# A change to a kernel

A Trainium2 kernel in raw Bass. Each change is traced through the code before it is run; then its result is given, and at the end why.

## The inputs

From the reference program:

~~~python
D_MODEL = 2048
BATCH = 1
SEQ = 256
DEPTH = 2
PLE_DIM = 256
N_MIXERS = 2
RET_HEADS = 8
RET_QK_DIM = D_MODEL // RET_HEADS
RET_V_DIM = 2 * D_MODEL // RET_HEADS
RET_PROJ = 2 * RET_HEADS * RET_QK_DIM + 2 * RET_HEADS * RET_V_DIM
RET_CHUNK = 128
ROPE_BASE = 10000.0
POOL_WIDTH = 2 * D_MODEL
POOL_WINDOWS = (2, 4, 8, 16)
POOL_GROUPS = len(POOL_WINDOWS)
POOL_GROUP_DIM = POOL_WIDTH // POOL_GROUPS
N_RET_LAYERS = (DEPTH + 1) // 2
N_POOL_LAYERS = DEPTH // 2
NORM_EPS = 1e-6
GN_EPS = 1e-5
kernel_name = "retnet_pool_interleaved_hybrid"
_drawn_inputs = setup_inputs
def setup_inputs(seed: int = 0) -> dict:
    key = jax.random.key(seed)
    ks = jax.random.split(key, 16)
    nrm = jax.random.normal
    f32 = jnp.float32
    x = nrm(ks[0], (BATCH, SEQ, D_MODEL), f32)
    p = nrm(ks[1], (DEPTH, BATCH, SEQ, PLE_DIM), f32)
    ret_norm = 1.0 + 0.02 * nrm(ks[2], (N_RET_LAYERS, D_MODEL), f32)
    ret_w_in = nrm(ks[3], (N_RET_LAYERS, D_MODEL, RET_PROJ), f32) * D_MODEL ** -0.5
    ret_w_out = nrm(ks[4], (N_RET_LAYERS, RET_HEADS * RET_V_DIM, D_MODEL), f32) * (RET_HEADS * RET_V_DIM) ** -0.5
    pool_norm = 1.0 + 0.02 * nrm(ks[5], (N_POOL_LAYERS, D_MODEL), f32)
    pool_w_in = nrm(ks[6], (N_POOL_LAYERS, D_MODEL, 2 * POOL_WIDTH), f32) * D_MODEL ** -0.5
    pool_w_group = nrm(ks[7], (N_POOL_LAYERS, POOL_GROUPS, POOL_GROUP_DIM, POOL_GROUP_DIM), f32) * POOL_GROUP_DIM ** -0.5
    pool_scale = 1.0 + 0.1 * nrm(ks[8], (N_POOL_LAYERS, POOL_WIDTH), f32)
    pool_w_out = nrm(ks[9], (N_POOL_LAYERS, POOL_WIDTH, D_MODEL), f32) * POOL_WIDTH ** -0.5
    ple_norm = 1.0 + 0.02 * nrm(ks[10], (DEPTH, D_MODEL), f32)
    ple_w_gate = nrm(ks[11], (DEPTH, D_MODEL, D_MODEL), f32) * D_MODEL ** -0.5
    ple_w_proj = nrm(ks[12], (DEPTH, PLE_DIM, D_MODEL), f32) * PLE_DIM ** -0.5
    final_norm = 1.0 + 0.02 * nrm(ks[13], (D_MODEL,), f32)
    return {"x": x, "p": p, "ret_norm": ret_norm, "ret_w_in": ret_w_in, "ret_w_out": ret_w_out,
            "pool_norm": pool_norm, "pool_w_in": pool_w_in, "pool_w_group": pool_w_group,
            "pool_scale": pool_scale, "pool_w_out": pool_w_out, "ple_norm": ple_norm,
            "ple_w_gate": ple_w_gate, "ple_w_proj": ple_w_proj, "final_norm": final_norm}
def setup_inputs(seed=0):
    import zlib
    import numpy as np
    out = dict(_drawn_inputs(seed))
    spreads = {}
    factors = {'ret_norm': 2.847, 'pool_norm': 5.36, 'ple_norm': 50.847, 'final_norm': 7.686}
    for name, (base, spread) in spreads.items():
        noise = np.random.default_rng([zlib.crc32(name.encode()), seed]).standard_normal(out[name].shape)
        drawn = base * np.exp(spread * noise) if base else spread * noise
        out[name] = __import__('jax').numpy.asarray(drawn.astype(out[name].dtype))
    for name, factor in factors.items():
        out[name] = (out[name] * factor).astype(out[name].dtype)
    return out
~~~

## The kernel

This version passes the check below. Parts that the changes do not touch are left out, as marked.

~~~python
from contextlib import ExitStack
import concourse.bass as bass
from concourse import mybir
F32 = mybir.dt.float32
F32R = mybir.dt.float32r
I32 = mybir.dt.int32
U16 = mybir.dt.uint16
ALU = mybir.AluOpType
ACT = mybir.ActivationFunctionType
AX = mybir.AxisListType
P = 128
D = 2048
TT = 2
SEQ = TT * P
COL = 512
NC = D // COL
KD = D // P
HEADS = 8
DK = D // HEADS
WINDOWS = (2, 4, 8, 16)
GROUPS = len(WINDOWS)
GDIM = 2 * D // GROUPS
KG = GDIM // P
# ... lines 24 to 26 left out
UNIT = 2
# ... lines 28 to 30 left out
KD_U = KD // UNIT
RO_U = COL // P // UNIT
PO_U = KG // UNIT
HEAD_U = 3 * KD_U + NC * RO_U
GROUP_U = 4 * KD_U + 2 * PO_U + NC * PO_U
EMB_U = NC
GATE_U = NC * KD_U
RET0 = 0
RET1 = 3 * KD_U
CLOSE_A = RET1 + (HEADS - 1) * HEAD_U
POOL0 = CLOSE_A + EMB_U + NC * RO_U + GATE_U
POOL1 = POOL0 + 4 * KD_U + 2 * PO_U
CLOSE_B = POOL1 + (GROUPS - 1) * GROUP_U
UNITS = CLOSE_B + EMB_U + NC * PO_U + GATE_U
PIECES = UNITS * UNIT // PIECE
STAGES = 5
MAGIC = 0x5F3759DF
NEWTON = 3
LAST = ((0, 0, COL, "C"), (1, 0, COL, "C"))
RS_STEPS = 3 + 3 * NEWTON
HEAD_STEPS = 3 + RS_STEPS
O_RET = (HEADS - 2) * NC
WARM = 18
PAD = WINDOWS[-1] // 2
WINDOW_STEPS = 5
U_FIRST = (KD_U + 3, 2 * KD_U + 3)
U_LATER = (2 * KD_U - 2, 3 * KD_U - 2)
# ... lines 58 to 71 stand in the diff
    def __init__(self, eng, sem):
        self.eng, self.sem, self.n, self.base = eng, sem, 0, 0
    def mark(self, ins):
        ins.then_inc(self.sem, 1)
        self.n += 1
    def wait(self):
        self.eng.wait_ge(self.sem, self.base + self.n)
def trunk(nc, stream, first0, first1, x, xT, pT, gains, pool_scale, final_gain, rope, decay, wider, counts, ident, out):
    with ExitStack() as ctx:
        def sb(name, shape, dt):
            return ctx.enter_context(nc.sbuf_tensor(name, shape, dt))
        def sem(name):
            return ctx.enter_context(nc.semaphore(name))
        idn = sb("idn", [P, P], F32)
        gain = sb("gain", [P, STAGES - 1, KD], F32)
        pscale = sb("pscale", [P, GROUPS * KG], F32)
# ... lines 88 to 99 left out
        sb("line_pad", [P, (-nc.sbuf_base % LINE) // 32 * 8], F32)
        w_raw = sb("w_raw", [P, RAW, PIECE * COL], F32)
        w_hi = sb("w_hi", [P, RING, UNIT * COL], F32R)
        w_lo = sb("w_lo", [P, RING, UNIT * COL], F32R)
        xa_hi = sb("xa_hi", [P, KD, SEQ], F32R)
        xa_lo = sb("xa_lo", [P, KD, SEQ], F32R)
        oT0 = nc.sbuf_base
        oT_hi = sb("oT_hi", [P, KG, SEQ], F32R)
        oT_lo = sb("oT_lo", [P, KG, SEQ], F32R)
        h = sb("h", [P, TT, D], F32)
        emb0 = nc.sbuf_base
        emb = sb("emb", [P, TT, D], F32)
        def turn_buffers(name, a, b, c):
            return (nc.alloc_sbuf_tensor_at("halves" + name, [P, TT, 2, COL], U16, offset=a),
                    nc.alloc_sbuf_tensor_at("halvesT" + name, [P, 2 * COL // P, SEQ], U16, offset=b),
# ... lines 115 to 122 stand in the diff
        arena0 = nc.sbuf_base
        assert arena0 % LINE == 0
        sb("arena", [P, ARENA_KB * 256], F32)
        def at(name, kb, shape, dt):
            return nc.alloc_sbuf_tensor_at(name, shape, dt, offset=arena0 + kb * 1024)
        ropec = at("ropec", 0, [P, TT, DK], F32)
        ropes = at("ropes", 4, [P, TT, DK], F32)
        dec = at("dec", 8, [P, HEADS, SEQ], F32)
        qk = at("qk", 16, [P, TT, COL], F32)
        qk2 = at("qk2", 20, [P, TT, COL], F32)
        pr = at("pr", 20, [P, SEQ + P], F32)
        pr_hi = at("pr_hi", 22, [P, SEQ + P], F32R)
        qkT_hi = at("qkT_hi", 24, [P, 4, SEQ], F32R)
        qkT_lo = at("qkT_lo", 28, [P, 4, SEQ], F32R)
# ... lines 137 to 139 left out
        first = nc.alloc_sbuf_tensor_at("first", [P, KD + UNIT * (SEQ + COL)], F32, offset=emb0 + 8192)
# ... lines 141 to 144 left out
            return slice(k0 * SEQ, k1 * SEQ)
        yn = at("yn", 40, [P, TT, COL], F32)
        pr_lo = at("pr_lo", 44, [P, SEQ + P], F32R)
        xb_hi = at("xb_hi", 0, [P, KD, SEQ], F32R)
        xb_lo = at("xb_lo", 16, [P, KD, SEQ], F32R)
        u = at("u", 0, [P, TT, COL], F32)
        uT = at("uT", 4, [P, 4, SEQ], F32)
        dT_hi = at("dT_hi", 8, [P, KG, SEQ], F32R)
        dT_lo = at("dT_lo", 16, [P, KG, SEQ], F32R)
        gm = at("gm", 24, [P, 2, TT, COL], F32)
        sums = [nc.alloc_sbuf_tensor_at(f"sums{i}", [P, 4, PAD + SEQ], F32,
                                        offset=arena0 + 32 * 1024 + i * 4 * (PAD + SEQ) * 4) for i in range(2)]
        d_tmp = sums[0][:, :, PAD:]
        wide = at("wide", 43, [P, GROUPS * (GROUPS - 1)], F32)
# ... lines 159 to 165 stand in the diff
        first_landed = [sem(f"first_landed{b}") for b in range(UNIT)]
        xT_landed = [sem(f"xT_landed{c}") for c in range(NC)]
        first_hi = sem("first_hi")
        first_lo = sem("first_lo")
        x0_hi = sem("x0_hi")
        x0_ready = sem("x0_ready")
        zero_ready = sem("zero_ready")
        gain_landed = sem("gain_landed")
        x_landed = [sem(f"x_landed{c}") for c in range(NC)]
        p_landed = sem("p_landed")
        rope_landed = sem("rope_landed")
        dec_landed = sem("dec_landed")
        idn_landed = sem("idn_landed")
        pscale_landed = sem("pscale_landed")
# ... lines 180 to 189 left out
        xT_ready = sem("xT_ready")
# ... lines 191 to 199 left out
        halvesT_landed = sem("halvesT_landed")
# ... lines 201 to 219 left out
        d_scaled = sem("d_scaled")
        d_hi_ready = sem("d_hi_ready")
        d_ready = sem("d_ready")
        psig_ready = sem("psig_ready")
        pg_ready = sem("pg_ready")
        m_ready = sem("m_ready")
        mT_done = sem("mT_done")
        mT_hi = sem("mT_hi")
        mT_ready = sem("mT_ready")
        fin_ready = sem("fin_ready")
        out_v = sem("out_v")
        out_a = sem("out_a")
        tile_done = sem("tile_done")
        z_tile = sem("z_tile")
        ssq_tile = sem("ssq_tile")
        rs_tile = sem("rs_tile")
        fin_tile = sem("fin_tile")
        h_tile = sem("h_tile")
        dve_step = sem("dve_step")
        block = ctx.enter_context(nc.Block())
        @block.sync
        def _(sp):
            def x_chunk(c):
                sp.dma_start(h[:, :, c * COL:(c + 1) * COL],
                             x[:, c * COL:(c + 1) * COL].rearrange("(t p) d -> p t d", p=P)).then_inc(x_landed[c], 16)
            def piece(s):
                sp.dma_start(w_raw[:, s, :], stream[s, :, :]).then_inc(w_landed[s], 16)
            sp.dma_start(first[:, 0:KD + SEQ + COL], first0).then_inc(first_landed[0], 16)
            sp.dma_start(w_raw[:, 0, UNIT * COL:], stream[0, :, UNIT * COL:]).then_inc(w_landed[0], 16)
            def xT_part(c):
                cols = x_cols(4 * c, 4 * c + 4)
                sp.dma_start(xT_raw[:, cols], xT[:, cols]).then_inc(xT_landed[c], 16)
            rounds = stream.rearrange("(i s) p n -> i s p n", s=RAW)
            def next_round(i, s):
                sp.wait_ge(lo_ready, i * (2 * RAW) + (2 * s + 2 - 2 * RAW))
                sp.dma_start(w_raw[:, s, :], rounds[i, s, :, :]).then_inc(w_landed[s], 16)
            piece(1)
            xT_part(1)
            x_chunk(0)
            piece(2)
            x_chunk(1)
            piece(3)
            xT_part(2)
            x_chunk(2)
            next_round(1, 0)
            x_chunk(3)
            xT_part(3)
            next_round(1, 1)
            sp.dma_start(ropec[:], rope[0]).then_inc(rope_landed, 16)
            sp.dma_start(ropes[:], rope[1]).then_inc(rope_landed, 16)
            next_round(1, 2)
            next_round(1, 3)
            def transpose_halves(bufs):
                for t in range(TT):
                    sp.dma_start_transpose(bufs[1][:, :, t * P:(t + 1) * P],
                                           bufs[0][:, t, :, :].rearrange("p two n -> p (two n)")).then_inc(halvesT_landed, 16)
            def pieces(u0, u1, loop, n, turns, bufs):
                for q in range(u0 // 2, u1 // 2):
                    for j, u in enumerate(turns):
                        if u == 2 * q - u0:
                            sp.wait_ge(halves_ready, n + (2 * j + 2))
                            sp.sem_inc(turn_begun, 1)
                            transpose_halves(bufs[j])
                    next_round(loop + q // RAW, q % RAW)
# ... lines 284 to 296 stand in the diff
            sp.wait_ge(out_v, 3)
            sp.wait_ge(out_a, 3)
            sp.dma_start(out[P:, 0:2 * COL], emb[:, 1, 0:2 * COL]).then_inc(stored, 16)
            sp.wait_ge(out_v, 4)
            sp.dma_start(out[P:, 3 * COL:], emb[:, 1, 3 * COL:]).then_inc(stored, 16)
            sp.wait_ge(stored, 4 * 16)
        @block.gpsimd
        def _(pool):
            pool.wait_ge(xT_landed[NC - 1], 16)
            pool.dma_start(idn[:], ident).then_inc(idn_landed, 16)
            pool.dma_start(gain[:], gains).then_inc(gain_landed, 16)
            pool.dma_start(pscale[:], pool_scale).then_inc(pscale_landed, 16)
            pool.wait_ge(rope_landed, 32)
            pool.dma_start(dec[:], decay).then_inc(dec_landed, 16)
# ... lines 311 to 317 left out
        def _(pe):
# ... lines 319 to 325 left out
                    pe.matmul(acc[pair][t][:, 0:n], xh, wl, start=False, stop=False)
                    mm = pe.matmul(acc[pair][t][:, 0:n], xl, wh, start=False, stop=last and b == UNIT - 1)
                return mm
            def unit(u, base, pair, hi, lo, k0, first, last, seg=0):
                pe.wait_ge(lo_ready, base + (u + 1))
                for t in range(TT):
                    mm = products(t, (seg + u) % RING, pair, hi, lo, k0, first, last)
                mm.then_inc(unit_used, 1)
            def transpose4(src, tiles):
                for j in range(4):
                    for t in range(TT):
                        mm = pe.transpose(side[j // 2][:, (j % 2) * SEQ + t * P:(j % 2) * SEQ + (t + 1) * P],
                                          src(t)[:, tiles + j * P:tiles + (j + 1) * P], idn[:])
# ... lines 339 to 350 stand in the diff
                transpose4(lambda t: yn[:, t, :], 0).then_inc(yT_done, 1)
            def qk_transposes(hd):
                pe.wait_ge(qk_ready, hd + 1)
                transpose4(lambda t: qk[:, t, :], 0).then_inc(qkT_done, 1)
            def scores(hd):
                pe.wait_ge(qkT_ready, hd + 1)
                for keys, queries, o in ((slice(0, P), slice(0, SEQ), 0), (slice(P, SEQ), slice(P, SEQ), SEQ)):
                    for j in range(2):
                        st = side[0][:, o:o + queries.stop - queries.start]
                        kh, kl = qkT_hi[:, 2 + j, keys], qkT_lo[:, 2 + j, keys]
                        qh, ql = qkT_hi[:, j, queries], qkT_lo[:, j, queries]
                        pe.matmul(st, kh, qh, start=j == 0, stop=False)
                        pe.matmul(st, kh, ql, start=False, stop=False)
# ... lines 364 to 390 left out
            def first_head():
                first_units()
                for u, (pair, k) in enumerate(FIRST):
# ... lines 394 to 435 left out
            def group(g, base, first, seg):
                o = 0 if first else NC * PO_U
# ... lines 438 to 440 left out
                for k in range(KD_U):
                    if first and k % 2 == 0:
                        pe.wait_ge(xT_ready, NC + k // 2 + 1)
                    unit(k, base, "A", xa_hi, xa_lo, k * UNIT, k == 0, k == KD_U - 1, seg)
                    if first and k == 1:
                        h_transposes(2, NC - 1)
# ... lines 447 to 452 left out
                if not first:
                    pe.wait_ge(m_ready, n2)
                    pe.wait_ge(mT_ready, n2)
                    for c in range(NC):
# ... lines 457 to 462 left out
                        for k in range(PO_U):
                            unit(2 * KD_U + c * PO_U + k, base, "BACB"[c], oT_hi, oT_lo, k * UNIT, k == 0,
                                 k == PO_U - 1, seg)
# ... lines 466 to 479 left out
                for k in range(PO_U):
                    unit(4 * KD_U + o + k, base, "A", dT_hi, dT_lo, k * UNIT, k == 0, k == PO_U - 1, seg)
                if not first:
                    pe.wait_ge(o_read, g * NC + (O_RET + NC))
                for k in range(PO_U):
                    unit(4 * KD_U + PO_U + o + k, base, "B", dT_hi, dT_lo, k * UNIT, k == 0, k == PO_U - 1, seg)
            def close(layer, base, seg, ou):
                for c in range(EMB_U):
# ... lines 488 to 513 left out
                last = EMB_U + NC * ou + GATE_U
                if layer == 1:
                    last -= RING
                for u in range(EMB_U, last):
                    c, k = divmod(u - EMB_U, ou)
                    z, kz = divmod(u - EMB_U - NC * ou, KD_U)
                    if c < NC:
                        if k == 0 and c in (1, 2):
                            pe.wait_ge(e_read, z0 + c + 2)
                        if k == 0 and c == 3:
                            pe.wait_ge(h_ready, h0 + 1)
                        unit(u, base, "BACB"[c], oT_hi, oT_lo, k * UNIT, k == 0, k == ou - 1, seg)
                    else:
                        if kz == 0 and z < 3:
                            pe.wait_ge(h_ready, h0 + z + 2)
                        if kz == 0 and z == 3:
                            pe.wait_ge(z_read, z0 + 2)
                        if z == 0 and kz % 2 == 0:
                            pe.wait_ge(xT_ready, NC * (2 * layer) + kz // 2 + 1)
                        unit(u, base, "ACBC"[z], xb_hi, xb_lo, kz * UNIT, kz == 0, kz == KD_U - 1, seg)
# ... lines 534 to 539 stand in the diff
            first_head()
            with pe.Fori(1, HEADS) as hd:
                head(hd, hd * HEAD_U + (RET1 - HEAD_U))
            close(0, CLOSE_A, CLOSE_A % RING, RO_U)
            group(0, POOL0, True, POOL0 % RING)
            with pe.Fori(1, GROUPS) as g:
                group(g, g * GROUP_U + (POOL1 - GROUP_U), False, POOL1 % RING)
            close(1, CLOSE_B, CLOSE_B % RING, PO_U)
            for i, (t, a, n, pair) in enumerate(LAST):
                for k in range(KD_U - RING, KD_U):
                    if i == 0:
                        pe.wait_ge(lo_ready, UNITS - KD_U + k + 1)
                    mm = products(t, (UNITS - KD_U + k) % RING, pair, xb_hi, xb_lo, k * UNIT, False, k == KD_U - 1, a, n)
                mm.then_inc(tile_done, 1)
        @block.scalar
        def _(act):
# ... lines 556 to 564 left out
            def squares(stage, c):
                if stage * NC + c:
                    act.wait_ge(ssq_ready, stage * NC + c)
                if stage == 0:
                    act.wait_ge(x_landed[c], 16)
                for t in range(TT):
                    sq = act.activation(junk[:, t, :], h[:, t, c * COL:(c + 1) * COL],
                                        ACT.Square, accum_out=ssq[:, stage, t, c:c + 1])
                sq.then_inc(ssq_ready, 1)
            def stream_hi(stage, c):
                hi = xb_hi if stage % 2 else xa_hi
                if (stage, c) in BY_PE:
                    act.wait_ge(hT_done, BY_PE.index((stage, c)) + 1)
                for j in range(4):
# ... lines 579 to 585 stand in the diff
            def x0_hi_part(k):
                act.wait_ge(xT_landed[k // 4], 16)
                if k == UNIT:
                    act.wait_ge(x0_ready, UNIT)
                act.activation(xa_hi[:, k, :], xT_raw[:, x_cols(k, k + 1)], ACT.Copy, scale=gain0[:, k:k + 1]).then_inc(x0_hi, 1)
            def first_units_hi():
                for u in range(2):
                    for b in range(UNIT):
                        if u == 0:
                            act.wait_ge(first_landed[b], 16)
                        if u == 1 and b == 0:
                            act.wait_ge(w_landed[0], 16)
                        i = u * UNIT + b
                        act.copy(w_hi[:, u, b * COL:(b + 1) * COL], w_first[b] if u == 0 else w_raw[:, 0, i * COL:(i + 1) * COL]
                                 ).then_inc((first_hi, hi_ready)[b], 1)
            def v_hi_part(hd, done):
                act.wait_ge(unit_used, done)
                for t in range(TT):
                    act.activation(v_hi[:, t, :], acc["C"][t][:], ACT.Copy, scale=rs[:, 0, t:t + 1]).then_inc(v_hi_ready, 1)
            def pr_hi_part(hd):
                act.wait_ge(pr_whole, hd + 1)
                act.copy(pr_hi[:], pr[:]).then_inc(pr_hi_ready, 1)
            def halves_of(src, bufs):
                for t in range(TT):
                    act.copy(bufs[0][:, t, :, :], src[:, t, :].bitcast(U16).rearrange("p (n two) -> p two n", two=2)
                             ).then_inc(halves_ready, 1)
            def words_of(n, bufs, dst):
                act.wait_ge(halvesT_landed, n * (16 * TT) + 16 * TT)
                for i in range(2):
                    act.copy(dst[:].bitcast(U16).rearrange("p k (n two) -> p two k n", two=2)[:, i, :, :],
# ... lines 616 to 624 stand in the diff
                act.wait_ge(words_ready, turn * 2 + 2)
                stream_hi(stage, c)
            def qk_halves(hd):
                act.wait_ge(qk_ready, hd + 1)
                halves_of(qk, in_emb)
            def qk_words(hd):
                act.wait_ge(yT_ready, hd)
                words_of(hd * 2 - 1, in_emb, words)
                act.wait_ge(words_ready, hd * 4)
                for b in range(2):
                    act.copy(qkT_hi[:, 2 * b:2 * b + 2, :], words[:, 2 * b:2 * b + 2, :]).then_inc(qkT_hi_ready, 1)
            def y_halves(hd):
                act.wait_ge(y_gated, hd + 1)
                halves_of(yn, in_emb)
            def y_words(hd):
                act.wait_ge(qkT_ready, hd + 1)
                words_of(hd * 2, in_emb, words)
# ... lines 642 to 677 left out
            def u_halves(n):
                act.wait_ge(u_ready, n + 1)
                halves_of(u, in_emb)
            def uT_part(n, turn):
                if not (isinstance(n, int) and n == 0):
                    act.wait_ge(d_scaled, n)
                words_of(turn, in_emb, uT)
            def m_halves(n, c):
                act.wait_ge(m_ready, n + 1)
                halves_of(gm[:, c, :, :], in_emb)
            def m_words(n, k0, c, turn):
                if c:
                    act.wait_ge(mT_ready, n)
                words_of(turn, in_emb, words)
                act.wait_ge(words_ready, turn * 2 + 2)
# ... lines 693 to 738 left out
                        qkT_hi_part(hd)
                    if u == (2 * KD_U + o if not first else 20):
                        pr_hi_part(hd)
                    if u == 2 * KD_U + 2:
                        if first:
                            act.wait_ge(rs_ready, 1)
                        v_hi_part(hd, base + 2 * KD_U)
            def group(g, base, first, seg, landings):
                o = 0 if first else NC * PO_U
                n2 = g * 2
                turn = POOL_TURNS if first else POOL_TURNS - 2 + g * 4
                turns = U_FIRST if first else U_LATER
                for u in range(4 * KD_U + 2 * PO_U + o):
                    split_hi(u, base, seg, landings)
# ... lines 753 to 761 stand in the diff
                    if not first and u == KD_U - 2:
                        m_words(n2 - 2, g * KG - KG, 0, turn)
                        m_halves(n2 - 1, 1)
                    if not first and u == 2 * KD_U - 3:
                        m_words(n2 - 1, g * KG - KG // 2, 1, turn + 1)
                    if u == KD_U + 2:
                        if first:
                            act.wait_ge(rs_ready, 3)
                        u_part(n2, "A", base + KD_U)
                    if u == 2 * KD_U + 2:
                        u_part(n2 + 1, "C", base + 2 * KD_U)
                    for i, at_u in enumerate(turns):
                        if u == at_u:
                            u_halves(n2 + i)
                        if u == at_u + LANDING:
                            uT_part(n2 + i, turn + (i if first else i + 2))
                        if u == at_u + LANDING + WINDOW_STEPS + 1:
# ... lines 779 to 783 left out
            def close(layer, base, ou):
                seg = base % (2 * RAW)
                turn0 = (TURNS, CLOSE_TURNS)[layer]
                for u in range(EMB_U + NC * ou + GATE_U):
                    split_hi(u, base, seg, landed(base))
                    if u == 3 and layer == 1:
                        m_hi_part(2 * GROUPS - 2, (GROUPS - 1) * KG, 0)
                    if u == 2 and layer == 0:
                        g_sigmoid(HEADS - 1, base)
                    if u == 5:
                        if layer == 0:
                            y_hi_part(HEADS - 1)
                        else:
                            m_hi_part(2 * GROUPS - 1, (GROUPS - 1) * KG + KG // 2, 1)
# ... lines 798 to 806 stand in the diff
                            if c == 0:
# ... lines 808 to 818 stand in the diff
            act.activation(warm[:], junk[:, 0, 0:1], ACT.Sigmoid)
            head(0, RET0, True, landed(0))
            with act.Fori(1, HEADS) as hd:
                head(hd, hd * HEAD_U + (RET1 - HEAD_U), False,
                     lambda u: hd * (HEAD_U // 8 * 16) + ((RET1 - HEAD_U + u) // 8 + 1) * 16)
            act.wait_ge(gain_landed, 16)
            close(0, CLOSE_A, RO_U)
            act.wait_ge(pscale_landed, 16)
            group(0, POOL0, True, POOL0 % 8, landed(POOL0))
            with act.Fori(1, GROUPS) as g:
                group(g, g * GROUP_U + (POOL1 - GROUP_U), False, POOL1 % 8,
                      lambda u: g * (GROUP_U // 8 * 16) + ((POOL1 - GROUP_U + u) // 8 + 1) * 16)
            close(1, CLOSE_B, PO_U)
# ... lines 832 to 858 left out
        def _(dve):
# ... lines 860 to 865 left out
            def rsqrt(dst, src, scale, eps):
                w = dst.shape[-1]
                nx, nt, ni = (a[:, 0:w] for a in (nx2, nt2, ni2))
                own.mark(dve.tensor_scalar(nx, src, scale, eps, ALU.mult, ALU.add))
# ... lines 870 to 872 left out
                own.mark(dve.tensor_scalar(dst.bitcast(I32), ni, -1, MAGIC, ALU.mult, ALU.add))
                own.wait()
                for i in range(NEWTON):
                    own.mark(dve.scalar_tensor_tensor(out=nt, in0=dst, scalar=-0.5, in1=nx, op0=ALU.mult, op1=ALU.mult))
                    own.wait()
                    own.mark(dve.tensor_tensor(nt, nt, dst, ALU.mult))
                    own.wait()
                    ins = dve.scalar_tensor_tensor(out=dst, in0=nt, scalar=1.5, in1=dst, op0=ALU.add, op1=ALU.mult)
                    if i < NEWTON - 1:
                        own.mark(ins)
                        own.wait()
                return ins
            def row_scale(stage):
                dve.wait_ge(ssq_ready, NC * (stage + 1))
                own.mark(dve.tensor_reduce(rstd[:], ssq[:, stage, :, :], AX.X, ALU.add))
                own.wait()
                rsqrt(rs[:, stage, :], rstd[:], 1.0 / D, NORM_EPS).then_inc(rs_ready, 1)
                dve.wait_ge(rs_ready, stage + 1)
            def stream_lo(stage, c):
                hi, lo = (xb_hi, xb_lo) if stage % 2 else (xa_hi, xa_lo)
                for j in range(4):
                    k = 4 * c + j
                    if j % 2 == 0:
# ... lines 896 to 902 stand in the diff
                ins.then_inc(xT_ready, 1)
            def x0_lo_part(k):
                dve.wait_ge(x0_hi, k + 1)
                dve.scalar_tensor_tensor(out=xa_lo[:, k, :], in0=x_first[k] if k < UNIT else xT_raw[:, x_cols(k, k + 1)], scalar=gain0[:, k:k + 1],
                                         in1=xa_hi[:, k, :].bitcast(F32), op0=ALU.mult, op1=ALU.subtract
                                         ).then_inc(x0_ready, 1)
            def first_units_lo():
                for u in range(2):
                    for b in range(UNIT):
                        if u == 0:
                            dve.wait_ge(first_landed[b], 16)
                            dve.tensor_scalar(xa_hi[:, b, :], x_first[b], gain0[:, b:b + 1], None, ALU.mult).then_inc(x0_hi, 1)
                            x0_lo_part(b)
# ... lines 916 to 921 left out
            def rotate(hd, done):
                dve.wait_ge(unit_used, done)
                for t in range(TT):
                    heads = acc["A"][t][:].rearrange("p (two d) -> p two d", d=DK)
                    dve.scalar_tensor_tensor(out=qk[:, t, :].rearrange("p (two d) -> p two d", d=DK), in0=heads,
# ... lines 927 to 929 left out
                    swapped = acc["A"][t][:].rearrange("p (h i two) -> p h i two", two=2, i=DK // 2)[:, :, :, ::-1]
                    ins = dve.scalar_tensor_tensor(
                        out=qk2[:, t, :].rearrange("p (h i two) -> p h i two", two=2, i=DK // 2), in0=swapped,
                        scalar=rs[:, 0, t:t + 1],
                        in1=ropes[:, t, :].rearrange("p (i two) -> p i two", two=2).unsqueeze(1)
# ... lines 935 to 1000 left out
            def window_step(g, n, i, turn):
                a, b = sums[(i + 1) % 2], sums[i % 2]
                core = slice(PAD, PAD + SEQ)
                if i == 0:
                    dve.wait_ge(words_ready, turn * 2 + 2)
# ... lines 1006 to 1083 left out
                            dve.wait_ge(dec_landed, 16)
                        decay_scores(hd)
                    if u == (2 * KD_U + o + 1 if not first else 21):
                        pr_lo_part(hd)
                    if u == 2 * KD_U + 2:
                        v_lo_part(hd)
                    if u == 2 * KD_U + o + 7:
                        normalise(hd)
            def group(g, base, first, seg):
                o = 0 if first else NC * PO_U
                n2 = g * 2
                turn = POOL_TURNS if first else POOL_TURNS - 2 + g * 4
                turns = U_FIRST if first else U_LATER
                for u in range(4 * KD_U + 2 * PO_U + o):
# ... lines 1098 to 1106 stand in the diff
                        for b in sums:
                            own.mark(dve.memset(b[:, :, 0:PAD], 0.0))
                    if not first and u == 2:
                        mix(n2 - 1, 1, "B", base)
                    if not first and u == KD_U - 2:
                        m_lo_part(n2 - 2, g * KG - KG, 0)
                    if not first and u == 2 * KD_U - 3:
                        m_lo_part(n2 - 1, g * KG - KG // 2, 1)
                    for c in range(NC):
                        if not first and u == 2 * KD_U + PO_U * (c + 1) + 2:
                            dve.wait_ge(unit_used, base + (2 * KD_U + PO_U * (c + 1)))
                            for t in range(TT):
                                hc = h[:, t, c * COL:(c + 1) * COL]
                                ins = dve.tensor_tensor(hc, acc["BACB"[c]][t][:], hc, ALU.add)
                            ins.then_inc(o_read, 1)
                    for i, at_u in enumerate(turns):
                        step = u - at_u - LANDING
                        if first and i == 0 and step == 0:
                            dve.wait_ge(inv_landed, 32)
                        if 0 <= step <= WINDOW_STEPS:
                            window_step(g, n2 + i, step, turn + (i if first else i + 2))
# ... lines 1128 to 1133 left out
                    if u == 4 * KD_U + o + PO_U + 2:
                        mix(n2, 0, "A", base + (4 * KD_U + o + PO_U))
            def close(layer, base, ou):
                seg = base % (2 * RAW)
                for u in range(EMB_U + NC * ou + GATE_U):
                    split_lo(u, base, seg)
                    if u == 3 and layer == 1:
                        m_lo_part(2 * GROUPS - 2, (GROUPS - 1) * KG, 0, True)
                    if u == 2:
                        if layer == 0:
                            gate_y(HEADS - 1)
                        else:
                            mix(2 * GROUPS - 1, 1, "B", base)
                    if u == 5:
                        if layer == 0:
                            y_lo_part(HEADS - 1, True)
                        else:
                            m_lo_part(2 * GROUPS - 1, (GROUPS - 1) * KG + KG // 2, 1, True)
                    for c in range(NC):
                        e = EMB_U + ou * (c + 1)
                        if u == e + 2:
                            dve.wait_ge(unit_used, base + e)
                            for t in range(TT):
# ... lines 1157 to 1163 stand in the diff
                            row_scale(2 * layer + 1)
                        if u == z + 2:
# ... lines 1166 to 1174 stand in the diff
                dve.wait_ge(h_ready, 3 * NC + c + 1)
                dve.tensor_tensor(emb[:, :, c * COL:(c + 1) * COL], h[:, :, c * COL:(c + 1) * COL],
                                  fgain[:, c * COL:(c + 1) * COL].unsqueeze(1).to_broadcast([P, TT, COL]), ALU.mult
                                  ).then_inc(fin_ready, 1)
            dve.memset(junk[:, 0, :], 0.0).then_inc(zero_ready, 1)
            head(0, RET0, True)
            start = own.n
            own.n = 0
            with dve.Fori(1, HEADS) as hd:
                own.base = hd * HEAD_STEPS + (start - HEAD_STEPS)
                head(hd, hd * HEAD_U + (RET1 - HEAD_U), False)
            assert own.n == HEAD_STEPS, own.n
            own.base, own.n = 0, start + (HEADS - 1) * HEAD_STEPS
            dve.wait_ge(gain_landed, 16)
            close(0, CLOSE_A, RO_U)
            dve.wait_ge(pscale_landed, 16)
            group(0, POOL0, True, POOL0 % 8)
            start, steps = own.n, 2 * WINDOW_STEPS
            own.n = 0
            with dve.Fori(1, GROUPS) as g:
                own.base = g * steps + (start - steps)
                group(g, g * GROUP_U + (POOL1 - GROUP_U), False, POOL1 % 8)
            assert own.n == steps, own.n
            own.base, own.n = 0, start + (GROUPS - 1) * steps
            close(1, CLOSE_B, PO_U)
# ... lines 1200 to 1271 left out
def _stream(ret_in, ret_out, pool_in, pool_group, pool_out, gate_w, proj_w):
# ... lines 1273 to 1299 left out
    for g in range(GROUPS):
        product(pool_in, KD, 0, (g * GDIM, COL))
        product(pool_in, KD, 0, (g * GDIM + COL, COL))
        if g:
            chunks(pool_out, KG, (g - 1) * KG)
        for c in range(2):
            product(pool_in, KD, 0, (2 * D + g * GDIM + c * COL, COL))
        for c in range(2):
            product(pool_group[g], KG, 0, (c * COL, COL))
    chunks(proj_w[1], KP, 0)
    chunks(pool_out, KG, (GROUPS - 1) * KG)
    chunks(gate_w[1], KD, 0)
    assert n[0] == UNITS
    return stream
def kernel(x, p, ret_norm, ret_w_in, ret_w_out, pool_norm, pool_w_in, pool_w_group, pool_scale, pool_w_out,
# ... lines 1315 to 1326 left out
    arrays = {
# ... lines 1328 to 1334 left out
        "pool_scale": a["pool_scale"][0].reshape(GROUPS * KG, P).T,
# ... lines 1336 to 1345 left out
~~~

## The check

Each version is built for the chip and then run in the instruction-level simulator with its race detector on. The run must end, and the outputs must be finite and agree with the reference within bounds. A version can fail by a data race, a semaphore race, a deadlock, NaN or inf, wrong values, a read of memory that it has not written, or a refusal by the build. The simulator fills memory that was never written with NaN and refuses most reads of bytes that still belong to an earlier tile. The race detector takes semaphore waits and drains, with what follows from them, as order. Queue order serves between TensorE's matmuls and transposes, except in the row-tile case below; on another engine it does not order a compute instruction's write after an earlier compute instruction's read, whatever the distance. It also counts as data races, when nothing orders them, two engines on one PSUM bank and 32-partition quadrant, reads included; two matmuls from different row tiles of one tiling mode into one bank and quadrant; and two Pool instructions in which different Q7 cores both read or both write the same 16 partitions, the cores being counted from each operand's start partition. A wait on an engine's compute instruction covers its earlier compute instructions. Most reads of SBUF or PSUM bytes last written under another tensor's name are refused, padding included.

## Change 1, to the kernel above

~~~diff
--- before.py
+++ after.py
@@ -58,14 +58,14 @@
 LANDING = 7
 TURNS = 2 * (HEADS - 1)
 Z0 = EMB_U + NC * RO_U
-H_TURNS = (tuple((2, c, Z0 + KD_U * (c + 1) + 3) for c in range(NC - 1)),
-           ())
-BY_PE = [(1, c) for c in range(0, NC)] + [(2, NC - 1)] + [(3, c) for c in range(NC)]
-JOIN = (None, 4, 6)
-AHEAD = 10
-LATE = Z0 + KD_U * (NC - 1) + 3 + JOIN[2] - (Z0 + GATE_U)
+Z1 = EMB_U + NC * PO_U
+H_TURNS = ((),
+           tuple((3, c, EMB_U + PO_U * (c + 1) + 3, join) for c, join in enumerate((Z1 - 3, Z1 + 1, Z1 + 4))))
+BY_PE = [(1, c) for c in range(NC)] + [(2, c) for c in range(0, NC)] + [(3, c) for c in range(NC - 1, NC)]
 POOL_TURNS = TURNS + len(H_TURNS[0])
 CLOSE_TURNS = POOL_TURNS + 4 * GROUPS - 2
+LATE = 3
+LAST_X = 4
 FIRST = [(p, k) for k in range(4) for p in "AC"] + [("A", k) for k in range(4, KD_U)] + [("C", k) for k in range(4, KD_U)]
 FIRST_X = {FIRST.index(("A", k)): k for k in range(1, KD_U)}
 class Steps:
@@ -115,8 +115,11 @@
                     nc.alloc_sbuf_tensor_at("words" + name, [P, COL // P, SEQ], F32, offset=c))
         in_emb = turn_buffers("_e", emb0, emb0 + 4096, emb0 + 8192)
         words = in_emb[2]
+        pT_hi0 = nc.sbuf_base
         pT_hi = sb("pT_hi", [P, 2, KP, SEQ], F32R)
+        pT_lo0 = nc.sbuf_base
         pT_lo = sb("pT_lo", [P, 2, KP, SEQ], F32R)
+        sig0 = nc.sbuf_base
         sig = sb("sig", [P, TT, COL], F32)
         p_raw = sig[:].rearrange("p t (k n) -> p t k n", n=SEQ)
         ARENA_KB = 48
@@ -159,7 +162,9 @@
         inv = at("inv", 44, [P, GROUPS, SEQ], F32)
         fgain = at("fgain", 32, [P, D], F32)
         half_oT = KG // 2 * SEQ * 4
-        in_close = (turn_buffers("_r", oT0 + half_oT, oT0 + KG * SEQ * 4 + half_oT, arena0 + 32 * 1024),)
+        in_close = (turn_buffers("_r", oT0 + half_oT, oT0 + KG * SEQ * 4 + half_oT, arena0 + 32 * 1024),
+                    [turn_buffers(f"_p{i}", halves_at, halvesT_at, sig0) for i, (halves_at, halvesT_at) in enumerate(
+                        ((arena0 + 40 * 1024, arena0 + 44 * 1024), (pT_hi0, pT_lo0)))])
         acc = {n: [ctx.enter_context(nc.psum_tensor(f"acc{n}{t}", [P, COL], F32)) for t in range(TT)] for n in "ABC"}
         side = [ctx.enter_context(nc.psum_tensor(f"side{b}", [P, COL], F32)) for b in range(2)]
         w_landed = [sem(f"w_landed{s}") for s in range(RAW)]
@@ -284,13 +289,12 @@
             pieces(2 * 2 * RAW, RET1, 0, 0, (), ())
             with sp.Fori(1, HEADS) as hd:
                 pieces(RET1, RET1 + HEAD_U, (hd - 1) * (HEAD_U // (2 * RAW)), hd * 4 - 4, (12, 20), [in_emb] * 2)
-            turns = [at_u + AHEAD - at_u % 2 for _stage, _c, at_u in H_TURNS[0]]
-            pieces(CLOSE_A, POOL0, 0, 2 * TURNS, turns[:-1], [in_close[0]] * len(turns[:-1]))
-            pieces(POOL0, POOL1, 0, 2 * POOL_TURNS - 2, (turns[-1] - (POOL0 - CLOSE_A), 20, 28), [in_close[0], in_emb, in_emb])
+            pieces(CLOSE_A, POOL0, 0, 2 * TURNS, (), ())
+            pieces(POOL0, POOL1, 0, 2 * TURNS + 0, (20, 28), [in_emb] * 2)
             with sp.Fori(1, GROUPS) as g:
                 pieces(POOL1, POOL1 + GROUP_U, (g - 1) * (GROUP_U // (2 * RAW)), g * 8 + (2 * POOL_TURNS - 4), (10, 16, 22, 30),
                        [in_emb] * 4)
-            pieces(CLOSE_B, UNITS, 0, 0, (), ())
+            pieces(CLOSE_B, UNITS, 0, 2 * CLOSE_TURNS, [at_u + 9 for _stage, _c, at_u, _join in H_TURNS[1]], [in_close[1][c % 2] for c in range(3)])
             sp.wait_ge(out_v, 2)
             sp.wait_ge(out_a, 2)
             sp.dma_start(out[0:P, :], emb[:, 0, :]).then_inc(stored, 16)
@@ -339,12 +343,9 @@
                 return mm
             def h_transposes(stage, c):
                 pe.wait_ge(h_ready, NC * (stage - 1) + c + 1)
-                if stage == 1 and c > 0:
-                    pe.wait_ge(xT_ready, c)
-                if stage == 2:
-                    pe.wait_ge(xT_ready, NC)
-                if stage == 3:
-                    pe.wait_ge(xT_ready, NC * 2 + c)
+                i = BY_PE.index((stage, c))
+                if i:
+                    pe.wait_ge(xT_ready, NC * (BY_PE[i - 1][0] - 1) + BY_PE[i - 1][1] + 1)
                 transpose4(lambda t: h[:, t, :], c * COL).then_inc(hT_done, 1)
             def y_transposes(hd):
                 pe.wait_ge(y_gated, hd + 1)
@@ -534,6 +535,8 @@
                     for cc in range(NC):
                         if u == EMB_U + ou * (cc + 1) and (2 * layer + 1, cc) in BY_PE:
                             h_transposes(2 * layer + 1, cc)
+                        if (2, cc) in BY_PE and cc < NC - 1 and layer == 0 and u == EMB_U + NC * ou + KD_U * (cc + 1) + 1:
+                            h_transposes(2, cc)
             pe.wait_ge(zero_ready, 1)
             for _i in range(WARM):
                 pe.matmul(side[0][:], junk[:, 0, 0:P], junk[:, 0, :], start=True, stop=True)
@@ -579,7 +582,7 @@
                     k = 4 * c + j
                     src = side[j // 2][:, (j % 2) * SEQ:(j % 2 + 1) * SEQ]
                     if (stage, c) not in BY_PE:
-                        src = in_close[stage // 3][2][:, j, :]
+                        src = (in_close[0] if stage == 2 else in_close[1][0])[2][:, j, :]
                     cp = act.activation(hi[:, k, :], src, ACT.Copy, scale=gain[:, stage, k:k + 1])
                     if j % 2:
                         cp.then_inc(hT_hi, 1)
@@ -616,9 +619,9 @@
                              bufs[1][:, 4 * i:4 * i + 4, :]).then_inc(words_ready, 1)
             def h_halves(stage, c):
                 act.wait_ge(h_ready, NC * (stage - 1) + c + 1)
-                halves_of(h[:, :, c * COL:(c + 1) * COL], in_close[stage // 3])
+                halves_of(h[:, :, c * COL:(c + 1) * COL], in_close[0] if stage == 2 else in_close[1][c % 2])
             def h_words(stage, c, turn):
-                bufs = in_close[stage // 3]
+                bufs = in_close[0] if stage == 2 else in_close[1][c % 2]
                 if stage > 1 and c:
                     act.wait_ge(xT_ready, NC * (stage - 1) + c)
                 words_of(turn, bufs, bufs[2])
@@ -753,9 +756,9 @@
                     if first and u == 2:
                         z_sigmoid(0, NC - 1, base)
                         finished(2 * NC - 1, 2)
-                    if first and u == LATE:
+                    if first and H_TURNS[0] and u == LATE:
                         h_words(2, NC - 2, POOL_TURNS - 1)
-                    if first and u == 4:
+                    if first and u == LAST_X:
                         stream_hi(2, NC - 1)
                     if not first and u == 0:
                         m_halves(n2 - 2, 0)
@@ -798,9 +801,9 @@
                     for c in range(NC):
                         if u == c + 3:
                             emb_out(layer, c, base)
-                        if u == EMB_U + NC * ou + 4 + c:
+                        if u == ((Z0 + 4, Z0 + 5, Z0 + 6, Z0 + 7), (Z1 - 7, Z1 - 2, Z1 + 2, Z1 + 7))[layer][c]:
                             finished(2 * layer * NC + c, 2 * layer + 1)
-                        if u == EMB_U + ou * (c + 1) + 3 and (2 * layer + 1, c) in BY_PE:
+                        if u == EMB_U + ou * (c + 1) + 3 and (2 * layer + 1, c) in BY_PE and not (H_TURNS[layer] and layer):
                             stream_hi(2 * layer + 1, c)
                         z = EMB_U + NC * ou + KD_U * (c + 1)
                         if u == z + 2:
@@ -808,11 +811,15 @@
                                 act.wait_ge(rs_ready, 2 * layer + 2)
                             z_sigmoid(layer, c, base + z)
                             finished((2 * layer + 1) * NC + c, 2 * layer + 2)
-                    for i, (stage, c, at_u) in enumerate(H_TURNS[layer]):
-                        if u == at_u + JOIN[stage]:
+                        if u == z + 4 and layer == 0 and (2, c) in BY_PE:
+                            stream_hi(2, c)
+                    for i, (stage, c, at_u, join) in enumerate(H_TURNS[layer]):
+                        if u == join:
                             h_words(stage, c, turn0 + i)
                         if u == at_u:
                             h_halves(stage, c)
+                    if H_TURNS[1] and layer == 1 and u == Z1 + 5:
+                        stream_hi(3, NC - 1)
             act.dma_start(first[:, KD + SEQ + COL:], first1).then_inc(first_landed[1], 16)
             act.dma_start(xT_raw[:, x_cols(2, 4)], xT[:, x_cols(2, 4)]).then_inc(xT_landed[0], 16)
             act.wait_ge(zero_ready, 1)
@@ -896,7 +903,7 @@
                         dve.wait_ge(hT_hi, 2 * (NC * (stage - 1) + c) + j // 2 + 1)
                     src = side[j // 2][:, (j % 2) * SEQ:(j % 2 + 1) * SEQ]
                     if (stage, c) not in BY_PE:
-                        src = in_close[stage // 3][2][:, j, :]
+                        src = (in_close[0] if stage == 2 else in_close[1][0])[2][:, j, :]
                     ins = dve.scalar_tensor_tensor(
                         out=lo[:, k, :], in0=src,
                         scalar=gain[:, stage, k:k + 1], in1=hi[:, k, :].bitcast(F32), op0=ALU.mult, op1=ALU.subtract)
@@ -1098,9 +1105,9 @@
                     split_lo(u, base, seg)
                     if first and u == 2:
                         add_gated(NC - 1)
-                    if first and u == LATE:
+                    if first and H_TURNS[0] and u == LATE:
                         stream_lo(2, NC - 2)
-                    if first and u == 4:
+                    if first and u == LAST_X:
                         stream_lo(2, NC - 1)
                         row_scale(2)
                         dve.wait_ge(xT_ready, 2 * NC)
@@ -1157,7 +1164,7 @@
                                 hc = h[:, t, c * COL:(c + 1) * COL]
                                 ins = dve.tensor_tensor(hc, acc["BACB"[c]][t][:], hc, ALU.add)
                             ins.then_inc(h_ready, 1)
-                        if u == e + 3 and (2 * layer + 1, c) in BY_PE:
+                        if u == e + 3 and (2 * layer + 1, c) in BY_PE and not (H_TURNS[layer] and layer):
                             stream_lo(2 * layer + 1, c)
                         z = EMB_U + NC * ou + KD_U * (c + 1)
                         if c == 0 and u == z + 1:
@@ -1166,9 +1173,13 @@
                             add_gated(layer * NC + c)
                             if layer == 1:
                                 final_gain_on(c)
-                    for stage, c, at_u in H_TURNS[layer]:
-                        if u == at_u + JOIN[stage]:
+                        if u == z + 4 and layer == 0 and (2, c) in BY_PE:
+                            stream_lo(2, c)
+                    for stage, c, at_u, join in H_TURNS[layer]:
+                        if u == join:
                             stream_lo(stage, c)
+                    if H_TURNS[1] and layer == 1 and u == Z1 + 5:
+                        stream_lo(3, NC - 1)
             def final_gain_on(c):
                 if c == 0:
                     dve.wait_ge(fgain_landed, 16)
~~~

### Trace

1. Hunks in order.
- Constants: `H_TURNS` empty for close 0, three DMA turns for stage 3; `BY_PE` now holds stage 1, stage 2 and (3,3); `LATE`, `LAST_X`, `JOIN`, `AHEAD`.
- Offsets `pT_hi0`, `pT_lo0`, `sig0`.
- `in_close` gains `_p0` and `_p1` sets: halves, halvesT and words tensors.
- sync: the turn lists of close 0, group 0 and close 1 (`halves_ready`, `halvesT_landed`).
- PE `h_transposes`: `xT_ready` wait by `BY_PE` index, plus new stage 2 calls (side banks).
- act `stream_hi`, `h_halves`, `h_words`: buffer choice.
- act group 0: `LATE`, `LAST_X`.
- act close: times of `finished`, `stream_hi`, `h_words`, `h_halves`.
- dve `stream_lo`, group and close: the matching moves.

2. Constants. KD_U=8, RO_U=2, PO_U=4, EMB_U=4, HEAD_U=32, GROUP_U=56. CLOSE_A=248, POOL0=292, POOL1=332, CLOSE_B=500, UNITS=552. Z0=12, Z1=20. `H_TURNS[1]` = (3,0,11,17), (3,1,15,21), (3,2,19,24). TURNS=14, POOL_TURNS=14, CLOSE_TURNS=28. Group 0 uses turns 14 and 15; group 1 uses 16..19; group 3 uses 24..27; close 1 uses 28, 29, 30. The sync bases agree: 28 for group 0, g*8+24 for the loop (32 at g=1), 56 for close 1. Numbering closes.

3. Stage 2 on PE. `h_transposes(2,cc)` follows units 21, 29, 37 of close 0. Does it deadlock? (2,0) waits for `h_ready` 5, given by `add_gated(0)` at dve u=22, and `xT_ready` 4. (2,1) waits for `xT_ready` 5, from `stream_lo(2,0)` at u=24. (2,2) waits for 6, from u=32; its own streams run at u=40, inside the 44 units. (2,3) runs in group 0 at k==1 with `xT_ready` 7, and is streamed at u=4. Group units k=0,2,4,6 wait for 5,6,7,8, the last given at u=4. No cycle shows. The side banks are rewritten only after the previous `xT_ready`, so that closes. `hT_done` indices 5..8 match the `BY_PE` positions.

4. Overwrite of xa by stage 2. The last xa readers are head units, earlier on PE than the transpose. `act.wait_ge(hT_done, ...)` covers them, and dve waits for `hT_hi`. Closed.

5. (3,3). PE waits after unit 20 for `h_ready` 12 (dve u=22) and for `xT_ready` 8. Streams of stage 3 run at 17, 21, 24 and Z1+5=25, giving `xT_ready` 13, 14, 15, 16 in order. PE units 20, 22, 24, 26 wait for 13, 14, 15, 16. Each stream comes at or before the unit number that needs it, or uses work already free: u=21 before unit 22, u=24 with unit 23 done, u=25 before unit 26. `finished` at 13, 18, 22, 27 comes after `h_ready` at dve 10, 14, 18, 22, and before `row_scale(3)` at 29. No deadlock shows.

6. Memory of the new turns. `halves_p0` is 4096 bytes at arena 40..44 KiB, over the tail of `sums[1]` (ends at 41216) and `wide`; `halvesT_p0` lies over `inv`. Their readers are on dve. act writes at u=11 after `h_ready` 9, which covers dve. `halves_p1` and `halvesT_p1` lie on pT; the emb units that read it are covered by dve's `unit_used` wait behind `h_ready` 10. `fgain` ends at 40 KiB. c=2 reuses `halves_p0` at u=19, after the turn 28 `words_of` wait at u=17 in intent. Closed only if that wait really proves turn 28 landed.

7. Does it? The wait is `act.wait_ge(halvesT_landed, n * (16 * TT) + 16 * TT)`, for n=28 at u=17: value 928. Before turn 28 the count is 896. sync issues turn 28 at relative position 20, turn 29 at 24, turn 30 at 28. `pieces` guards turn 29 by `halves_ready` 60, made by act at u=15, and by the preceding `next_round` for relative unit 22: q=261, i=65, s=1, so `lo_ready` >= 520+4-8=516, that is 16 units of close 1. act at u=15 comes before act's wait at u=17, and dve's `split_lo(15)` does not depend on that wait. Nothing orders turn 29's issue after turn 28's landing or after the u=17 wait.

8. Is there another link? `turn_begun` is incremented by sync before the issue; no printed line reads it, and `words_of` as printed waits only for `halvesT_landed`. PE unit 20 waits for `xT_ready` 13 from u=17, yet turn 29 needs only units up to 15. So turns 28 and 29, four transposes of 16 each, can be in flight on one semaphore. 928 can be met by part of turn 28 and part of turn 29. The Trainium skill (DMA: Bandwidth & Descriptors) says completion is not FIFO per issuing engine, and that two DMAs sharing a semaphore can let a wait pass early; it asks for one semaphore per in-flight slot.

9. Middle and last trip. Turn 29's wait is 960 at act u=21. Turn 30 needs `halves_ready` 62 (act u=19) and `lo_ready` 520 (20 units). The same overlap exists. Turn 30's wait, 992 at u=24, is the whole total and is sound. Other users of the semaphore, in a looped group: halves at u=0 with words at 6, then halves at 6 with words at 13, then halves at 14 with words at 21, then halves at 22 with words at 29. There the next halves follow the previous wait on act, so one turn is in flight. Only close 1 overlaps.

10. Names. `h_words(3,1,...)` writes `bufs[2]` of `in_close[1][1]`, which is `words_p1` at `sig0`. `stream_hi` and `stream_lo` read `in_close[1][0][2]`, which is `words_p0` at the same bytes. For c=0 and c=2 the names agree; for c=1 the bytes were last written as `words_p1`. That read, at u=21, would be refused too. It stands four units after the first ambiguous wait.

11. Remaining: z_sigmoid rewrites `sig` at u=30 after `rs_ready` 4 from dve, later than `stream_lo(3,2)`. `words` reuse at u=21 waits for `xT_ready` 9, weak by number, since it is already passed after the first stage 3... correction follows.

12. Correction: the wait is NC*(3-1)+1=9, while step 5 numbered stage 3 from 13. Stages add four each: stage 1 gives 1..4, stage 2 gives 5..8, stage 3 gives 9..12. PE's `NC * (2 * layer) + kz // 2 + 1` is 9..12 at layer 1. The numbers of step 5 shift by four and its order stands; the `words` reuse is closed by 9.

13. Weighing. Two faults stand. The first met is at u=17: a wait on `halvesT_landed` for 928 that increments of turn 29 can also meet, unordered by any printed line. The second is the `words_p0` read of `words_p1` bytes at u=21, certain if the run gets that far. The expected first failure is the semaphore race, with the refused read as the close alternative.

Verdict before the run: it fails with a semaphore race (chance of passing: 5 in 100).

### Result

The version failed with a semaphore race.

~~~text
SemaphoreRace: Activation (I-5646) waits for semaphore $145 halvesT_landed >= 928, which can be met by SP (I-675) (incremented it to 912), SP (I-676) (incremented it to 928) and also by SP (I-683) (incremented it to 944), SP (I-684) (incremented it to 960): on hardware the wait may pass after either.
~~~

## Trying a fix

Steps 7 and 8 found this: Activation's wait for 928 counts turn 28 (I-675, I-676), while turn 29 (I-683, I-684) is unordered. SP must let each turn land before issuing one from other buffers. Step 10's name slip, `words_p0` read for `words_p1`, is mended too.

~~~diff
--- before.py
+++ after.py
@@ -284,4 +284,6 @@
                         if u == 2 * q - u0:
                             sp.wait_ge(halves_ready, n + (2 * j + 2))
+                            if j and bufs[j] is not bufs[j - 1]:
+                                sp.wait_ge(halvesT_landed, (n + 2 * j) * 16)
                             sp.sem_inc(turn_begun, 1)
                             transpose_halves(bufs[j])
@@ -583,5 +585,5 @@
                     src = side[j // 2][:, (j % 2) * SEQ:(j % 2 + 1) * SEQ]
                     if (stage, c) not in BY_PE:
-                        src = (in_close[0] if stage == 2 else in_close[1][0])[2][:, j, :]
+                        src = (in_close[0] if stage == 2 else in_close[1][c % 2])[2][:, j, :]
                     cp = act.activation(hi[:, k, :], src, ACT.Copy, scale=gain[:, stage, k:k + 1])
                     if j % 2:
@@ -904,5 +906,5 @@
                     src = side[j // 2][:, (j % 2) * SEQ:(j % 2 + 1) * SEQ]
                     if (stage, c) not in BY_PE:
-                        src = (in_close[0] if stage == 2 else in_close[1][0])[2][:, j, :]
+                        src = (in_close[0] if stage == 2 else in_close[1][c % 2])[2][:, j, :]
                     ins = dve.scalar_tensor_tensor(
                         out=lo[:, k, :], in0=src,
~~~

SP waits for 928 before turn 29 and for 960 before turn 30, so later increments follow the ones that Activation counts. SP waits only for its own issued transposes, which depend on nothing later, so no deadlock shows. Both stream readers now name the words tensor that `h_words` wrote. The remaining risk is a left-out user of `turn_begun` or of the overlaid arena and `sig` bytes; the printed orders there seem to close. Chance of passing: 77 in 100.

The patched version passed the check.

The pass shows that the orders the patch adds suffice in the simulator; the patched version was not run on a chip. It cures the early wait, but gives up having two transposing turns in flight; Activation can still prepare the next halves meanwhile. "SP must let each turn land" is too strong: a semaphore per turn in flight would also serve. No run tested the two `c % 2` hunks alone.

## Why change 1 failed

An increment that a wait did not count is safe when it is ordered after the wait or after the increments that the wait counted. Turn 29's were ordered after neither. The Trainium skill's page "DMA: Bandwidth & Descriptors" gives the hardware side: completion is not FIFO per issuing engine.

By that page, a chip could read `halvesT_p0` before turn 28 has landed, giving stale words (not run).

Before the change `H_TURNS[1]` was `()`, so close 1 had no DMA turns to overlap.

The trace in hindsight. Steps 7 and 8 decided it, and the message confirms them.

Step 5 is false in "giving `xT_ready` 13, 14, 15, 16": the waits are `NC * (2 * layer) + kz // 2 + 1`, so 9 to 12, as step 12 corrects. Step 8 repeats it with "waits for `xT_ready` 13", where 9 is right. Step 11 is false in calling the wait for 9 "weak by number": the wait proves that stage 3's first stream is done, which is what the reuse needs, as step 12 says.

Step 9's "Only close 1 overlaps" rests for the heads on left-out lines. The patch's guard adds no wait there, because their turns share `in_emb`, so the passing run bears the claim out.

Step 10's second fault follows from the printed names and the check's rule, but no run showed it: the first run stopped earlier, and the patched version no longer has it.

To carry over. When a change lets a second DMA turn on the same semaphore be issued before the first turn's wait, check what orders that issue after the wait or after the first turn's landing. If nothing does, add that order, or give each turn in flight its own semaphore, with later thresholds recounted.
